# # Start-up of the first RMS norm and the first projection tiles: halved weight loads and quartered splits, sum of squares moved behind the first matmuls

A Trainium2 kernel in raw Bass, reviewed for correctness before it was run.

## The reference

~~~python
import jax, jax.numpy as jnp
from jax import lax
import numpy as np
D_MODEL = 2048
BATCH = 1
SEQ = 512
DEPTH = 1
HEAD_DIM = 64
ATTN_HEADS = 16
ATTN_KV_HEADS = 4
ATTN_GROUP = ATTN_HEADS // ATTN_KV_HEADS
ATTN_WIDTH = ATTN_HEADS * HEAD_DIM
KV_WIDTH = ATTN_KV_HEADS * HEAD_DIM
WINDOW = 128
BLOCK = 128
RWKV_HEADS = 16
RWKV_HEAD_SIZE = 64
RWKV_WIDTH = RWKV_HEADS * RWKV_HEAD_SIZE
DECAY_RANK = 64
ICLR_RANK = 64
VRES_RANK = 32
GATE_RANK = 160
SHIFT_WIDTH = 3 * RWKV_WIDTH + DECAY_RANK + ICLR_RANK + GATE_RANK
FFN_HIDDEN = -(-8 * D_MODEL // (3 * 256)) * 256
IN_SPLITS = (ATTN_WIDTH, KV_WIDTH, KV_WIDTH, SHIFT_WIDTH, D_MODEL, D_MODEL)
N_IN = sum(IN_SPLITS)
NORM_EPS = 1e-5
LNX_EPS = 64e-5
kernel_name = 'hybrid_swa_sink_alibi_rwkv7_gated_swiglu'
def split_last(t, sizes):
    idx = np.cumsum(np.array(sizes))[:-1].tolist()
    return jnp.split(t, idx, axis=-1)
def rms_norm(x, g):
    x32 = x.astype(jnp.float32)
    y = x32 * lax.rsqrt(jnp.mean(x32 * x32, axis=-1, keepdims=True) + NORM_EPS)
    return (y * g.astype(jnp.float32)).astype(x.dtype)
def token_shift_mix(p, mu):
    prev = jnp.pad(p, ((0, 0), (1, 0), (0, 0)))[:, :-1]
    return p + (prev - p) * mu
def alibi_slopes():
    return jnp.exp2(-8.0 * jnp.arange(1, ATTN_HEADS + 1, dtype=jnp.float32) / ATTN_HEADS)
def sliding_window_attention(q, k, v, sinks):
    B, T, _ = q.shape
    nb = T // BLOCK
    qb = q.reshape(B, nb, BLOCK, ATTN_KV_HEADS, ATTN_GROUP, HEAD_DIM)
    kb = k.reshape(B, nb, BLOCK, ATTN_KV_HEADS, HEAD_DIM)
    vb = v.reshape(B, nb, BLOCK, ATTN_KV_HEADS, HEAD_DIM)
    def with_prev(t):
        prev = jnp.concatenate([jnp.zeros_like(t[:, :1]), t[:, :-1]], axis=1)
        return jnp.concatenate([prev, t], axis=2)
    kw, vw = with_prev(kb), with_prev(vb)
    s = jnp.einsum('bnqkgd,bnskd->bnkgqs', qb, kw).astype(jnp.float32) * (HEAD_DIM ** -0.5)
    qi = jnp.arange(BLOCK)[:, None]
    kj = jnp.arange(2 * BLOCK)[None, :]
    dist = BLOCK + qi - kj
    kpos = (jnp.arange(nb)[:, None] - 1) * BLOCK + jnp.arange(2 * BLOCK)[None, :]
    valid = ((dist >= 0) & (dist < WINDOW))[None] & (kpos >= 0)[:, None, :]
    slopes = alibi_slopes().reshape(ATTN_KV_HEADS, ATTN_GROUP)
    s = s - slopes[:, :, None, None] * dist.astype(jnp.float32)
    s = jnp.where(valid[None, :, None, None], s, -jnp.inf)
    sink = jnp.broadcast_to(sinks.astype(jnp.float32).reshape(ATTN_KV_HEADS, ATTN_GROUP, 1, 1),
                            s.shape[:-1] + (1,))
    p = jax.nn.softmax(jnp.concatenate([s, sink], axis=-1), axis=-1)[..., :-1]
    o = jnp.einsum('bnkgqs,bnskd->bnqkgd', p.astype(v.dtype), vw)
    return o.reshape(B, T, ATTN_WIDTH)
def rwkv7_time_mix(r, k, v, dw, da, dg, decay_up, decay_bias, iclr_up, iclr_bias, gate_up,
                   k_k, k_a, r_k, lnx_w, lnx_b):
    B, T, C = r.shape
    H, N = RWKV_HEADS, RWKV_HEAD_SIZE
    f32 = jnp.float32
    w_log = -jax.nn.softplus(-(decay_bias + jnp.tanh(dw) @ decay_up).astype(f32)) - 0.5
    decay = jnp.exp(-jnp.exp(w_log))
    a = jax.nn.sigmoid((iclr_bias + da @ iclr_up).astype(f32))
    g = jax.nn.sigmoid(dg) @ gate_up
    kk = (k * k_k).astype(f32).reshape(B, T, H, N)
    kk = kk / jnp.maximum(jnp.sqrt(jnp.sum(kk * kk, axis=-1, keepdims=True)), 1e-12)
    k_mod = k.astype(f32) * (1.0 + (a - 1.0) * k_a.astype(f32))
    def heads_tm(t):
        return t.astype(f32).reshape(B, T, H, N).transpose(1, 0, 2, 3)
    def step(S, inp):
        r_t, w_t, k_t, v_t, kk_t, a_t = inp
        sa = jnp.einsum('bhij,bhj->bhi', S, -kk_t)
        S = (S * w_t[:, :, None, :] + sa[..., None] * (kk_t * a_t)[:, :, None, :]
             + v_t[..., None] * k_t[:, :, None, :])
        return S, jnp.einsum('bhij,bhj->bhi', S, r_t)
    S0 = jnp.zeros((B, H, N, N), f32)
    _, y = lax.scan(step, S0, (heads_tm(r), heads_tm(decay), heads_tm(k_mod), heads_tm(v),
                               kk.transpose(1, 0, 2, 3), heads_tm(a)))
    y = y.transpose(1, 0, 2, 3)
    mean = jnp.mean(y, axis=-1, keepdims=True)
    var = jnp.mean(jnp.square(y - mean), axis=-1, keepdims=True)
    y = ((y - mean) * lax.rsqrt(var + LNX_EPS)).reshape(B, T, C)
    y = y * lnx_w.astype(f32) + lnx_b.astype(f32)
    r4 = r.astype(f32).reshape(B, T, H, N)
    bonus = jnp.sum(r4 * k_mod.reshape(B, T, H, N) * r_k.astype(f32), axis=-1, keepdims=True)
    y = y + (bonus * v.astype(f32).reshape(B, T, H, N)).reshape(B, T, C)
    return y.astype(r.dtype) * g
def setup_inputs(seed: int = 0) -> dict:
    key = jax.random.key(seed)
    ks = jax.random.split(key, 32)
    L, D, C = DEPTH, D_MODEL, RWKV_WIDTH
    def nrm(k, shape, scale):
        return jax.random.normal(k, shape, jnp.float32) * scale
    def uni(k, shape, lo, hi):
        return jax.random.uniform(k, shape, jnp.float32, lo, hi)
    return {
        'x': nrm(ks[0], (BATCH, SEQ, D), 1.0),
        'norm_mix': 1.0 + nrm(ks[1], (L, D), 0.02),
        'norm_ffn': 1.0 + nrm(ks[2], (L, D), 0.02),
        'norm_final': 1.0 + nrm(ks[3], (D,), 0.02),
        'w_in': nrm(ks[4], (L, D, N_IN), D ** -0.5),
        'attn_sinks': nrm(ks[5], (L, ATTN_HEADS), 0.5),
        'tshift_mix': uni(ks[6], (L, SHIFT_WIDTH), 0.0, 1.0),
        'decay_up': nrm(ks[7], (L, DECAY_RANK, C), 0.1 * DECAY_RANK ** -0.5),
        'decay_bias': uni(ks[8], (L, C), -5.0, 1.0),
        'iclr_up': nrm(ks[9], (L, ICLR_RANK, C), 0.1 * ICLR_RANK ** -0.5),
        'iclr_bias': nrm(ks[10], (L, C), 0.1),
        'gate_up': nrm(ks[11], (L, GATE_RANK, C), GATE_RANK ** -0.5),
        'k_k': 0.85 + nrm(ks[12], (L, C), 0.05),
        'k_a': 1.0 + nrm(ks[13], (L, C), 0.05),
        'r_k': nrm(ks[14], (L, RWKV_HEADS, RWKV_HEAD_SIZE), 0.1),
        'lnx_w': 1.0 + nrm(ks[15], (L, C), 0.02),
        'lnx_b': nrm(ks[16], (L, C), 0.02),
        'vres_down': nrm(ks[17], (L - 1, D, VRES_RANK), D ** -0.5),
        'vres_mix': uni(ks[18], (L - 1, VRES_RANK), 0.0, 1.0),
        'vres_up': nrm(ks[19], (L - 1, VRES_RANK, C), VRES_RANK ** -0.5),
        'vres_bias': 1.0 + nrm(ks[20], (L - 1, C), 0.1),
        'w_branch_attn': nrm(ks[21], (L, ATTN_WIDTH, D), ATTN_WIDTH ** -0.5),
        'w_branch_rwkv': nrm(ks[22], (L, C, D), C ** -0.5),
        'w_out': nrm(ks[23], (L, D, D), D ** -0.5),
        'ffn_gate': nrm(ks[24], (L, D, FFN_HIDDEN), D ** -0.5),
        'ffn_up': nrm(ks[25], (L, D, FFN_HIDDEN), D ** -0.5),
        'ffn_down': nrm(ks[26], (L, FFN_HIDDEN, D), FFN_HIDDEN ** -0.5),
    }
def reference(x, norm_mix, norm_ffn, norm_final, w_in, attn_sinks, tshift_mix, decay_up,
              decay_bias, iclr_up, iclr_bias, gate_up, k_k, k_a, r_k, lnx_w, lnx_b,
              vres_down, vres_mix, vres_up, vres_bias, w_branch_attn, w_branch_rwkv, w_out,
              ffn_gate, ffn_up, ffn_down):
    v_first = None
    for l in range(DEPTH):
        h = rms_norm(x, norm_mix[l])
        p = h @ w_in[l]
        q, k_att, v_att, rw, gate_a, gate_b = split_last(p, IN_SPLITS)
        rw = token_shift_mix(rw, tshift_mix[l])
        r, k, v, dw, da, dg = split_last(
            rw, (RWKV_WIDTH, RWKV_WIDTH, RWKV_WIDTH, DECAY_RANK, ICLR_RANK, GATE_RANK))
        if l == 0:
            v_first = v
        else:
            dv = token_shift_mix(h @ vres_down[l - 1], vres_mix[l - 1])
            v = v + (v_first - v) * jax.nn.sigmoid(vres_bias[l - 1] + dv @ vres_up[l - 1])
        y_attn = sliding_window_attention(q, k_att, v_att, attn_sinks[l])
        y_rwkv = rwkv7_time_mix(r, k, v, dw, da, dg, decay_up[l], decay_bias[l], iclr_up[l],
                                iclr_bias[l], gate_up[l], k_k[l], k_a[l], r_k[l],
                                lnx_w[l], lnx_b[l])
        merged = (jax.nn.sigmoid(gate_a) * (y_attn @ w_branch_attn[l])
                  + jax.nn.sigmoid(gate_b) * (y_rwkv @ w_branch_rwkv[l]))
        x = x + merged @ w_out[l]
        h = rms_norm(x, norm_ffn[l])
        x = x + (jax.nn.silu(h @ ffn_gate[l]) * (h @ ffn_up[l])) @ ffn_down[l]
    return rms_norm(x, norm_final)
_drawn_inputs = setup_inputs
def setup_inputs(seed=0):
    import zlib
    import numpy as np
    out = dict(_drawn_inputs(seed))
    spreads = {}
    factors = {'norm_mix': 4.288,
     'norm_ffn': 13.488,
     'norm_final': 25.405,
     'attn_sinks': 154.244,
     'decay_up': 22.786,
     'iclr_up': 4.41,
     'iclr_bias': 4.307,
     'k_k': 45.403,
     'k_a': 3.442,
     'lnx_w': 64.0,
     'lnx_b': 64.0}
    for name, (base, spread) in spreads.items():
        noise = np.random.default_rng([zlib.crc32(name.encode()), seed]).standard_normal(out[name].shape)
        drawn = base * np.exp(spread * noise) if base else spread * noise
        out[name] = __import__('jax').numpy.asarray(drawn.astype(out[name].dtype))
    for name, factor in factors.items():
        out[name] = (out[name] * factor).astype(out[name].dtype)
    return out
~~~

## The kernel before

This version passed the check below.

Parts that the change does not touch are left out, as marked.

~~~python
import math
from contextlib import ExitStack
import numpy as np
import concourse.bass as bass
from concourse import mybir
P = 128
D_MODEL, T_SEQ = 2048, 512
KD = D_MODEL // P
HEADS, HD = 16, 64
KV_HEADS = 4
GROUP = HEADS // KV_HEADS
WIDTH = HEADS * HD
KV_WIDTH = KV_HEADS * HD
PAIRS = WIDTH // P
BLOCK = 128
OPERAND_ALIGN = 1024
NB = T_SEQ // BLOCK
CHUNK = 64
LEVELS = 5
HALF = P // 2
LAMBDA = math.exp(-0.5)
DECAY_RANK, ICLR_RANK, GATE_RANK = 64, 64, 160
FFN_HIDDEN = -(-8 * D_MODEL // (3 * 256)) * 256
GROUPS_F = 4
FG = FFN_HIDDEN // P // GROUPS_F
NORM_EPS, LNX_EPS = 1e-5, 64e-5
OUT_PARTS = (1, 1, 2, 4, 4, 4)
assert sum(OUT_PARTS) == KD
SLOT = KD * P
DSLOT = FG * P
STAGES = KV_HEADS // 2
ATT_TILES = 2 + GROUP
LOW0 = STAGES * ATT_TILES
N_LOW = 3
RW0 = LOW0 + N_LOW
RW_TILES = 7
MERGE0 = RW0 + PAIRS * RW_TILES
OUT0 = MERGE0 + KD
FFN0 = OUT0 + KD
FGRP = 2 * FG + KD
C_MUK, C_MUR, C_MUV, C_DB, C_IB, C_KK, C_KA, C_RK, C_LW, C_LB = range(10)
NCST = 10
UNITS = 2 * NB
ATT_FILL = ({"first": 8, "scores": 4, "probs0": 4, "probs1": 4, "out": 10},
            {"first": 8, "scores": 2, "probs0": 2, "probs1": 2, "out": 4})
FILL_TILE0 = (ATT_TILES, LOW0, RW0)
for _g in range(STAGES):
    assert (NB * (sum(ATT_FILL[_g].values()) - ATT_FILL[_g]["first"]) + ATT_FILL[_g]["first"]
            == (FILL_TILE0[_g + 1] - FILL_TILE0[_g]) * KD)
FILL = {"prep": 4, "tok": 3, "solve": 2, "level_a": 2, "level_b": 1, "join_a": 2, "join_b": 2,
        "rhs": 3, "u": 3, "state": 2, "y": 2, "center": 2}
assert (FILL["prep"] + FILL["tok"] + FILL["solve"] + LEVELS * (FILL["level_a"] + FILL["level_b"])
        + FILL["join_a"] + FILL["join_b"] + NB * (FILL["rhs"] + FILL["u"] + FILL["state"])
        + FILL["y"] + FILL["center"]) == 4 * KD
def index(i, per, off):
    return i * per + off, off % 2, i * (per // 2) + off // 2
def ffn_index(g, i, off):
    off += FFN0
    return g * FGRP + i * 2 + off, off % 2, g * (FGRP // 2) + i + off // 2
class Arena:
    def __init__(self, nc, at):
        self.nc, self.at = nc, at
    def __call__(self, name, shape, dt=mybir.dt.float32):
        size = int(np.prod(shape)) * (1 if dt == mybir.dt.uint8 else 4)
        t = self.nc.alloc_sbuf_tensor_at(name, [P] + list(shape), dt, offset=self.at)
        self.at += -(-size // 32) * 32
        return t
def build_layer(nc, xT, w_slots, w_ups, w_gu, w_down, norms, pair_cst, low_mu,
                sinks, consts, scan_lq, level_masks, att_cst, out):
    f32, f32r, u8 = mybir.dt.float32, mybir.dt.float32r, mybir.dt.uint8
    ALU, ACT = mybir.AluOpType, mybir.ActivationFunctionType
    AX = mybir.AxisListType.X
    MUL, ADD, SUB = ALU.mult, ALU.add, ALU.subtract
    V, A, PE = nc.vector, nc.scalar, nc.tensor
    gates_dram = nc.dram_tensor("gates_dram", (4 * PAIRS, P, T_SEQ), f32, kind="Internal").ap()
    y_dram = nc.dram_tensor("y_dram", (2 * PAIRS, P, T_SEQ), f32, kind="Internal").ap()
    x2_dram = nc.dram_tensor("x2_dram", (KD, P, T_SEQ), f32, kind="Internal").ap()
# ... lines 78 to 84 left out
    wlo = [keep(f"wlo{s}", [SLOT], f32r) for s in range(2)]
    H_hi = keep("H_hi", [KD, T_SEQ], f32r)
    H_lo = keep("H_lo", [KD, T_SEQ], f32r)
    front = Arena(nc, keep.at)
    low = [front(f"low{i}", [T_SEQ]) for i in range(3)]
    lowmu = front("lowmu", [3])
    rstd1 = front("rstd1", [T_SEQ])
    proj = front("proj", [T_SEQ + 1])
    tmp1 = front("tmp1", [T_SEQ])
    ups = [front(f"ups{i}", [3, P]) for i in range(2)]
    start = Arena(nc, front.at)
    X = start("X", [KD, T_SEQ])
    sq = [start(f"sq{i}", [T_SEQ]) for i in range(4)]
    sqsum = [start(f"sqsum{i}", [T_SEQ]) for i in range(2)]
    qkv = Arena(nc, front.at)
    qT = [qkv(f"qT{g}", [GROUP, T_SEQ]) for g in range(STAGES)]
    kT = [qkv(f"kT{g}", [T_SEQ]) for g in range(STAGES)]
    vT = [qkv(f"vT{g}", [T_SEQ]) for g in range(STAGES)]
    vtok = [qkv(f"vtok{g}", [NB, P]) for g in range(STAGES)]
    assert qkv.at <= start.at
    att = Arena(nc, start.at)
    pT = att("pT", [2, 2, T_SEQ])
    yatt = [att(f"yatt{g}", [GROUP, T_SEQ]) for g in range(STAGES)]
    att_const = att("att_const", [2 * BLOCK + HEADS])
    dist = att_const[:, 0:2 * BLOCK]
    slopes = att_const[:, 2 * BLOCK:2 * BLOCK + HEADS]
# ... lines 111 to 135 left out
    Y = rw("Y", [2, NB, P])
# ... lines 137 to 144 left out
    S, SA = rw("S", [P]), rw("SA", [P])
# ... lines 146 to 165 left out
    facc, fsq = fend("facc", [T_SEQ]), fend("fsq", [T_SEQ])
    assert ffn.at <= merged_end
    assert max(rw.at, att.at, early.at, late.at, fend.at) <= nc.sbuf_usable_end
    with ExitStack() as ctx:
        def sem(name):
            return ctx.enter_context(nc.semaphore(name))
        dense = [ctx.enter_context(nc.psum_tensor(f"dense{i}", [P, T_SEQ], f32)) for i in range(2)]
        R = [ctx.enter_context(nc.psum_tensor(f"work{i}", [P, T_SEQ], f32)) for i in range(6)]
        RX, RW, RP = (R[3], R[2]), R[4], (R[5], R[0])
        RL = (R[2], R[0])
        raw_loaded = [sem(f"raw_loaded{s}") for s in range(2)]
        hi_ready, lo_ready = sem("hi_ready"), sem("lo_ready")
        tile_done = sem("tile_done")
        evacuated = sem("evacuated")
        cst_loaded, att_loaded, rw_loaded = sem("cst_loaded"), sem("att_loaded"), sem("rw_loaded")
        norms_loaded = sem("norms_loaded")
        x_loaded = [sem(f"x_loaded{g}") for g in range(KD // 2)]
        sq_ready, ss_done = sem("sq_ready"), sem("ss_done")
        sq_used = [sem("sq_used_even"), sem("sq_used_odd")]
        ms_ready, rms_ready = sem("ms_ready"), sem("rms_ready")
        h_hi_ready, h_lo_ready = sem("h_hi_ready"), sem("h_lo_ready")
        low_ready, shifted = sem("low_ready"), sem("shifted")
        vt_done, vtok_ready = sem("vt_done"), sem("vtok_ready")
        scores_done, stats_ready, exp_done = sem("scores_done"), sem("stats_ready"), sem("exp_done")
        probs_ready, pt_done, pt_read = sem("probs_ready"), sem("pt_done"), sem("pt_read")
        pv_done, pv_read = sem("pv_done"), sem("pv_read")
        yatt_stored = sem("yatt_stored")
        ups_loaded = [sem(f"ups_loaded{s}") for s in range(2)]
        cp_ready, ups_done, up_read = sem("cp_ready"), sem("ups_done"), sem("up_read")
        cum_ready, exps_ready = sem("cum_ready"), sem("exps_ready")
        ksq_ready, kn_done, kn_read, kn_root = (
# ... lines 197 to 262 left out
                    self.step(self.pos // KD, self.pos % KD)
                    self.pos += 1
        block = ctx.enter_context(nc.Block())
        @block.sync
        def _(sp):
            def load(ix, src=None, cols=SLOT):
                n, s, _ = ix
                src = w_slots[n] if src is None else src
                if not (isinstance(n, int) and n < 2):
                    sp.wait_ge(lo_ready, n - 1)
                sp.dma_start(raw[s][:, 0:cols], src).then_inc(raw_loaded[s], 16)
            sp.dma_start(norm_g[:], norms).then_inc(norms_loaded, 16)
            for g in range(KD // 2):
                if g == 1:
                    load(index(0, 2, 0))
                    load(index(0, 2, 1))
                sp.dma_start(X[:, 2 * g:2 * g + 2, :],
                             xT[2 * g:2 * g + 2].rearrange("k p t -> p k t")).then_inc(x_loaded[g], 16)
            sp.dma_start(cst[:], consts).then_inc(cst_loaded, 16)
            load(index(0, 2, 2))
            sp.dma_start(lowmu[:], low_mu).then_inc(att_loaded, 16)
            sp.dma_start(att_const[:], att_cst).then_inc(att_loaded, 16)
            sp.dma_start(sink[:], sinks).then_inc(att_loaded, 16)
            for n in range(3, RW0 + 2):
                load(index(0, 2, n))
            sp.wait_ge(pv_read, STAGES * NB)
            sp.wait_ge(yatt_stored, 16 * STAGES)
            sp.dma_start(scanlq[:], scan_lq).then_inc(rw_loaded, 16)
            sp.dma_start(masks_f32, level_masks).then_inc(rw_loaded, 16)
            sp.dma_start(cp_all[:], pair_cst).then_inc(rw_loaded, 16)
            for p in range(PAIRS):
# ... lines 294 to 338 left out
            for t in range(1, 5):
                for u in range(2):
                    load(ffn_index(0, t, u), w_gu[t * 2 + u])
                if t == 1:
                    sp.wait_ge(tile_done, FFN0)
                m = slice(4 * (t - 1), 4 * t)
                sp.dma_start(resid[:, m, :], x2_dram[m].rearrange("k p t -> p k t")
# ... lines 346 to 357 left out
                sp.wait_ge(out_ready, m + count)
                sp.dma_start(out[m:m + count].rearrange("k p t -> p k t"), resid[:, m:m + count, :]
                             ).then_inc(out_stored, 16)
                m += count
            sp.wait_ge(out_stored, 16 * len(OUT_PARTS))
        @block.gpsimd
        def _(pool):
            def low_part(ix, cols=SLOT):
                n, s, _ = ix
                pool.wait_ge(hi_ready, n + 1)
                nc.gpsimd.tensor_tensor(wlo[s][:, 0:cols], raw[s][:, 0:cols],
                                        whi[s][:, 0:cols].bitcast(f32), SUB).then_inc(lo_ready, 1)
            pool.wait_ge(lo_ready, 1)
            low_part(index(0, 2, 1))
            nc.gpsimd.memset(sqsum[1][:], 0.0)
            for k in range(1, KD, 2):
                pool.wait_ge(sq_ready, k + 1)
                nc.gpsimd.drain()
                nc.gpsimd.tensor_tensor(sqsum[1][:], sqsum[1][:], sq[k % 4][:], ADD
                                        ).then_inc(sq_used[1], 1)
            low_part(index(0, 2, 2))
            with pool.Fori(1, MERGE0 // 2) as i:
                for u in range(2):
                    low_part(index(i, 2, 1 + u))
            assert MERGE0 % 2
            low_part(index(0, 2, MERGE0))
            low_part(index(0, 2, MERGE0 + 1))
            for k in range(PAIRS):
                pool.wait_ge(yb_hi, k + 1)
                nc.gpsimd.tensor_tensor(H_lo[:, k, :], ystage[:, k, :], H_hi[:, k, :].bitcast(f32), SUB
                                        ).then_inc(attn_lo, 1)
            with pool.Fori(1, (FFN0 - MERGE0) // 2) as i:
                for u in range(2):
# ... lines 391 to 399 left out
        def _(act):
# ... lines 401 to 403 left out
            act.sem_inc(y_stored, 16)
            for s in range(2):
                act.sem_inc(gate_stored[s], 16)
                act.sem_inc(x2_stored[s], 16)
            def copy(dst, src, scale=1.0):
                return A.activation(dst, src, ACT.Copy, scale=scale)
            def split(ix, cols=SLOT):
                n, s, h = ix
                act.wait_ge(raw_loaded[s], h * 16 + 16)
                if not (isinstance(n, int) and n < 2):
                    act.wait_ge(tile_done, n - 1)
                copy(whi[s][:, 0:cols], raw[s][:, 0:cols]).then_inc(hi_ready, 1)
            act.wait_ge(norms_loaded, 16)
            def hi_part(k):
                act.wait_ge(x_loaded[k // 2], 16)
                copy(H_hi[:, k, :], X[:, k, :], norm_g[:, 0, k:k + 1]).then_inc(h_hi_ready, 1)
            def square(k):
                if k >= 4:
                    act.wait_ge(sq_used[k % 2], k // 2 - 1)
                A.activation(sq[k % 4][:], X[:, k, :], ACT.Square).then_inc(sq_ready, 1)
            hi_part(0)
            hi_part(1)
            split(index(0, 2, 0))
            square(0)
            square(1)
            split(index(0, 2, 1))
            for k in range(2, KD):
                hi_part(k)
                square(k)
            act.wait_ge(tile_done, 1)
            copy(kT[0][:], dense[0][:]).then_inc(evacuated, 1)
            split(index(0, 2, 2))
            act.wait_ge(tile_done, 2)
            copy(vT[0][:], dense[1][:]).then_inc(evacuated, 1)
            act.wait_ge(ms_ready, 1)
            A.activation(rstd1[:], rstd1[:], ACT.Sqrt).then_inc(rms_ready, 1)
            for n in range(1, ATT_TILES):
                split(index(0, 2, n + 2))
            for g in range(STAGES):
                def next_tile(tile, k):
                    if k == KD - 1:
                        split(index(0, 2, FILL_TILE0[g] + tile + 2))
                fill = Fill(next_tile, ATT_FILL[g])
                def exps(d, e):
                    W = 2 * (g * NB + d) + e
                    act.wait_ge(stats_ready, W + 1)
                    for h in range(GROUP):
                        p_h = probs[W % 4][:, h, first_key(d):2 * BLOCK]
                        A.activation(p_h, p_h, ACT.Exp,
# ... lines 453 to 455 left out
                def turned(d, e):
                    act.wait_ge(pt_done, 2 * (g * NB + d) + e + 5)
                    if d:
                        copy(pT[:, e, 0, :], R[5][:])
                    copy(pT[:, e, 1, :], R[0][:]).then_inc(pt_read, 1)
                act.wait_ge(vt_done, g + 1)
                copy(vtok[g][:], by_block(R[0][:])).then_inc(vtok_ready, 1)
                for e in range(2):
                    exps(0, e)
                fill("first")
                for d in range(NB):
                    D = g * NB + d
# ... lines 468 to 487 left out
            for i in range(PAIRS // 2):
                for u in range(2):
                    p = i * 2 + u
                    c = cp[u]
                    def front_tile(j):
                        split(index(i, 2 * RW_TILES, RW0 + u * RW_TILES + j + 2))
                    def gate_step(tile, k):
# ... lines 495 to 510 left out
                    A.activation(icl[:], R[1][:], ACT.Sigmoid, bias=c[:, C_IB:C_IB + 1]
                                 ).then_inc(up_read, 1)
                    copy(gbuf[:], R[2][:]).then_inc(up_read, 1)
                    act.wait_ge(cum_ready, p + 1)
                    A.activation(a_in[:], csum[:], ACT.Exp, scale=-LAMBDA)
# ... lines 516 to 519 left out
                    act.wait_ge(kn_read, p + 1)
                    A.activation(tmp1[:], tmp1[:], ACT.Sqrt).then_inc(kn_root, 1)
                    front_tile(2)
                    fill("prep")
                    for bank, dst, count in ((R[1], btok, 1), (R[2], ktok, 2), (R[0], vtk, 3)):
                        act.wait_ge(tok_done, p * 3 + count)
                        copy(dst[:], by_block(bank[:])).then_inc(tok_read, 1)
                    fill("tok")
                    for w in range(2 * NB):
                        act.wait_ge(g_read, p * (2 * NB) + w + 1)
                        copy(Lt[:, w % 2, w // 2, :], g_bank(w)[:, 0:P]).then_inc(l_read, 1)
                    fill("solve")
                    for e in range(2):
# ... lines 533 to 537 left out
                    act.wait_ge(lv_done, p + 1)
                    copy(lv[:], by_block(R[1][:])).then_inc(lv_read, 1)
                    for level in range(LEVELS):
                        act.wait_ge(w1_done, p * LEVELS + level + 1)
                        copy(W1[:], R_half(RW)).then_inc(w1_read, 1)
                        act.wait_ge(x_done, p * LEVELS + level + 1)
                        for e in range(2):
# ... lines 545 to 548 left out
                    act.wait_ge(join_w_done, p + 1)
                    copy(join_w, R[4][0:CHUNK, :]).then_inc(join_w_read, 1)
                    act.wait_ge(join_x_done, p + 1)
                    copy(join_x, R[3][0:CHUNK, :]).then_inc(join_x_read, 1)
                    fill("join_a")
                    fill("join_b")
                    for t in range(NB):
                        if t + 1 < NB:
                            act.wait_ge(s_ready, p * NB + t + 1)
                            copy(SA[:], S[:], carry[:, t:t + 1]).then_inc(sa_ready, 1)
                        act.wait_ge(m2_done, p * NB + t + 1)
                        copy(utok[:, t, :], R[3][:, 0:P]).then_inc(u_ready, 1)
                        if t:
                            fill("u")
# ... lines 563 to 566 left out
                    act.wait_ge(y_done, p + 1)
                    copy(csum[:], R[5][:]).then_inc(y_ready, 1)
                    fill("y")
                    act.wait_ge(cen_done, p + 1)
                    copy(kkbuf[:], R[0][:])
                    A.activation(tmp1[:], R[0][:], ACT.Square).then_inc(cen_read, 1)
                    fill("center")
                    act.wait_ge(var_read, p + 2)
                    A.activation(tmp2[:], tmp2[:], ACT.Sqrt).then_inc(var_root, 1)
            act.wait_ge(tile_done, MERGE0)
            for k in range(KD - 1):
                act.wait_ge(ystage_loaded[k // 2], 16)
                copy(H_hi[:, k, :], ystage[:, k, :]).then_inc(yb_hi, 1)
            act.wait_ge(y_fin, PAIRS)
            copy(H_hi[:, KD - 1, :], bonus[:]).then_inc(yb_hi, 1)
            with act.Fori(0, KD // 2) as i:
                for u in range(2):
                    m = i * 2 + u
                    split(index(i, 2, MERGE0 + u + 2))
                    act.wait_ge(mrg_ready, m + 1)
                    copy(tile_of(M_hi, m), mrg[u][:]).then_inc(m_hi_ready, 1)
            with act.Fori(0, KD // 2) as i:
                for u in range(2):
# ... lines 590 to 593 left out
                    act.wait_ge(acc_ready, m + 1)
                    A.activation(sqx[:], x2[u][:], ACT.Square).then_inc(x2sq_ready, 1)
                    copy(tile_of(H_hi, m), x2[u][:], norm_g[:, 1, bass.ds(m, 1)]).then_inc(x2_hi, 1)
            act.wait_ge(ms2_ready, 1)
            A.activation(rstd[:], rstd[:], ACT.Sqrt).then_inc(rms2_ready, 1)
            def hidden(g, t, cols):
                for u in range(2):
# ... lines 601 to 605 left out
                    if u == 1:
                        act.wait_ge(hid_ready, hn + 1)
                        copy(tile_of(G_hi, t), hid[:]).then_inc(g_hi_ready, 1)
            def last_square(m):
                act.wait_ge(fin_ready, m + 1)
                act.wait_ge(acc_ready, m + KD + 1)
                A.activation(fsq[:], tile_of(resid, m), ACT.Square).then_inc(fsq_ready, 1)
            def hidden_tiles(g):
                with act.Fori(0, FG - 1) as t:
# ... lines 615 to 627 left out
                    last_square(i * 2 + u)
            for m in (KD - 2, KD - 1):
                last_square(m)
            act.wait_ge(ms2_ready, 2)
            A.activation(rstd[:], rstd[:], ACT.Sqrt).then_inc(rms2_ready, 1)
        @block.vector
        def _(dve):
            dve.sem_inc(var_read, 1)
            dve.sem_inc(bank_read, 2)
            dve.sem_inc(acc_ready, 1)
            def fence():
                V.drain()
            V.memset(proj[:, 0:1], 0.0)
            dve.wait_ge(norms_loaded, 16)
            V.memset(sqsum[0][:], 0.0)
            for k in range(KD):
                dve.wait_ge(h_hi_ready, k + 1)
                V.scalar_tensor_tensor(H_lo[:, k, :], X[:, k, :], norm_g[:, 0, k:k + 1],
                                       H_hi[:, k, :].bitcast(f32), MUL, SUB).then_inc(h_lo_ready, 1)
                if k == 1:
                    dve.wait_ge(hi_ready, 1)
                    V.tensor_tensor(wlo[0][:], raw[0][:], whi[0][:].bitcast(f32), SUB
                                    ).then_inc(lo_ready, 1)
                if k % 2:
                    dve.wait_ge(sq_ready, k)
                    fence()
                    V.tensor_tensor(sqsum[0][:], sqsum[0][:], sq[(k - 1) % 4][:], ADD
                                    ).then_inc(sq_used[0], 1)
            dve.wait_ge(ss_done, 1)
            V.tensor_scalar(rstd1[:], R[0][:], 1.0 / D_MODEL, NORM_EPS, MUL, ADD).then_inc(ms_ready, 1)
            dve.wait_ge(rms_ready, 1)
            V.reciprocal(rstd1[:], rstd1[:])
            fence()
            dve.wait_ge(evacuated, 4)
            V.tensor_tensor(kT[0][:], kT[0][:], rstd1[:], MUL)
            V.tensor_tensor(vT[0][:], vT[0][:], rstd1[:], MUL)
            def evacuate(dst, n, s):
                dve.wait_ge(tile_done, n + 1)
                V.tensor_tensor(dst, rstd1[:], dense[s][:], MUL).then_inc(evacuated, 1)
            def evacuate_qkv(g, j):
                n = g * ATT_TILES + j
# ... lines 669 to 672 left out
                else:
                    dve.wait_ge(tile_done, n + 1)
                    V.scalar_tensor_tensor(qT[g][:, j - 2, :], dense[n % 2][:], HD ** -0.5, rstd1[:],
                                           MUL, MUL).then_inc(evacuated, 1)
            def shift(dst, mu, scratch=tmp1):
                fence()
                cur, prev = proj[:, 1:T_SEQ + 1], proj[:, 0:T_SEQ]
                V.tensor_tensor(scratch[:], prev, cur, SUB)
                fence()
                V.scalar_tensor_tensor(dst, scratch[:], mu, cur, MUL, ADD).then_inc(shifted, 1)
            for j in range(2, ATT_TILES):
                evacuate_qkv(0, j)
            dve.wait_ge(att_loaded, 48)
            for g in range(STAGES):
# ... lines 687 to 695 left out
                def stats(d, e):
                    D = g * NB + d
                    W = 2 * D + e
# ... lines 699 to 715 left out
                    V.tensor_scalar(negmax[s][:], rowmax[s][:], -1.0, None, MUL)
                    V.tensor_tensor(sinkexp[s][:], sinks_e, rowmax[s][:], SUB).then_inc(stats_ready, 1)
                def normalise(d, e):
                    W = 2 * (g * NB + d) + e
# ... lines 720 to 750 left out
            for i in range(PAIRS // 2):
                for u in range(2):
# ... lines 753 to 764 left out
                    V.tensor_copy(c[:], tile_of(cp_all, p))
                    V.drain().then_inc(cp_ready, 1)
                    evacuate(proj[:, 1:T_SEQ + 1], n0, s0)
                    shift(kbuf[:], col(C_MUK))
                    fence()
                    V.tensor_scalar(kkbuf[:], kbuf[:], col(C_KK), None, MUL)
                    fence()
                    V.tensor_tensor(tmp1[:], kkbuf[:], kkbuf[:], MUL).then_inc(ksq_ready, 1)
                    dve.wait_ge(up_read, p * 3 + 3)
                    V.tensor_tensor_scan(csum[:], scan_mask, grow[:], 0.0, MUL, ADD)
# ... lines 775 to 781 left out
                    V.tensor_tensor(carry[:, 0:NB - 1].unsqueeze(2),
                                    by_block(csum[:])[:, 0:NB - 1, P - 1:P],
                                    middle[:, 1:NB].unsqueeze(2), ADD)
                    V.tensor_tensor(zn, by_block(csum[:]), by_block(grow[:]), SUB).then_inc(cum_ready, 1)
                    V.tensor_scalar(tmp2[:], icl[:], 1.0, col(C_KA), SUB, MUL)
                    fence()
# ... lines 788 to 793 left out
                    dve.wait_ge(kn_done, p + 1)
                    V.tensor_scalar(tmp1[:], R[3][:], 1e-24, None, ALU.max).then_inc(kn_read, 1)
                    fence()
                    V.tensor_tensor(q, by_block(rbuf[:]), by_block(a_in[:]), MUL)
# ... lines 798 to 805 left out
                    fence()
                    V.tensor_tensor(icl[:], tmp1[:], grow[:], MUL).then_inc(prep_ready, 1)
                    evacuate(proj[:, 1:T_SEQ + 1], n0 + 2, s0)
                    shift(vbuf[:], col(C_MUV))
# ... lines 810 to 869 left out
                    dve.wait_ge(var_done, p + 1)
                    V.tensor_scalar(tmp2[:], R[1][:], LNX_EPS, None, ADD).then_inc(var_read, 1)
                    dve.wait_ge(var_root, p + 1)
                    V.reciprocal(tmp1[:], tmp2[:])
# ... lines 874 to 881 left out
            for k in range(PAIRS, KD):
                dve.wait_ge(yb_hi, k + 1)
                V.tensor_tensor(H_lo[:, k, :], ystage[:, k, :] if k < KD - 1 else bonus[:],
                                H_hi[:, k, :].bitcast(f32), SUB).then_inc(rwkv_lo, 1)
            with dve.Fori(0, KD // 2) as i:
                for u in range(2):
# ... lines 888 to 891 left out
                    V.tensor_tensor(mtmp[:], gin[u][:, 0, :], a_bank[:], MUL)
                    dve.wait_ge(tile_done, m + MERGE0 + 1)
                    V.tensor_tensor(mrg[u][:], gin[u][:, 1, :], b_bank[:], MUL).then_inc(merge_read, 1)
                    fence()
                    V.tensor_tensor(mrg[u][:], mrg[u][:], mtmp[:], ADD).then_inc(mrg_ready, 1)
                    dve.wait_ge(m_hi_ready, m + 1)
                    V.tensor_tensor(tile_of(M_lo, m), mrg[u][:], tile_of(M_hi, m).bitcast(f32), SUB
                                    ).then_inc(m_lo_ready, 1)
            V.memset(sqacc[:], 0.0)
            with dve.Fori(0, KD // 2) as i:
                for u in range(2):
# ... lines 903 to 905 left out
                    dve.wait_ge(x2_stored[u], i * 16 + 16)
                    dve.wait_ge(tile_done, m + OUT0 + 1)
                    V.tensor_tensor(x2[u][:], xin[u][:], bank[:], ADD).then_inc(bank_read, 1)
                    V.drain().then_inc(x2_ready, 1)
                    dve.wait_ge(x2sq_ready, m + 1)
                    V.tensor_tensor(sqacc[:], sqacc[:], sqx[:], ADD).then_inc(acc_ready, 1)
                    dve.wait_ge(x2_hi, m + 1)
                    V.scalar_tensor_tensor(tile_of(H_lo, m), x2[u][:], norm_g[:, 1, bass.ds(m, 1)],
                                           tile_of(H_hi, m).bitcast(f32), MUL, SUB
                                           ).then_inc(x2_lo, 1)
            dve.wait_ge(ss2_done, 1)
            V.tensor_scalar(rstd[:], R[2][:], 1.0 / D_MODEL, NORM_EPS, MUL, ADD).then_inc(ms2_ready, 1)
            dve.wait_ge(rms2_ready, 1)
            V.reciprocal(rstd[:], rstd[:])
            fence()
            def hidden_tiles(g):
                with dve.Fori(0, FG) as t:
                    n, s, _ = ffn_index(g, t, 0)
                    hn = g * FG + t
                    dve.wait_ge(tile_done, n + 1)
                    V.tensor_tensor(gate_n[:], rstd[:], dense[s][:], MUL).then_inc(bank_read, 1)
                    V.drain().then_inc(gate_n_ready, 1)
                    dve.wait_ge(tile_done, n + 2)
                    V.tensor_tensor(hid[:], rstd[:], dense[1 - s][:], MUL).then_inc(bank_read, 1)
                    fence()
                    dve.wait_ge(silu_ready, hn + 1)
# ... lines 932 to 935 left out
            def down_tile(g, i, u):
                n, s, _ = ffn_index(g, i, 2 * FG + u)
                m = i * 2 + u
                dve.wait_ge(tile_done, n + 1)
                V.tensor_tensor(tile_of(resid, m), tile_of(resid, m), dense[s][:], ADD
                                ).then_inc(bank_read, 1)
# ... lines 942 to 949 left out
            fence()
            def last_down(i, u, add=True):
                down_tile(GROUPS_F - 1, i, u)
                V.drain().then_inc(fin_ready, 1)
                if add:
                    dve.wait_ge(fsq_ready, i * 2 + u + 1)
                    V.tensor_tensor(facc[:], facc[:], fsq[:], ADD).then_inc(acc_ready, 1)
            with dve.Fori(0, KD // 2 - 1) as i:
                for u in range(2):
# ... lines 959 to 961 left out
            dve.wait_ge(ss2_done, 2)
            V.tensor_scalar(rstd[:], R[2][:], 1.0 / D_MODEL, NORM_EPS, MUL, ADD).then_inc(ms2_ready, 1)
            dve.wait_ge(rms2_ready, 2)
            V.reciprocal(rstd[:], rstd[:])
# ... lines 966 to 970 left out
        def _(pe):
            pe.sem_inc(pt_done, 4)
            pe.sem_inc(ups_done, 2)
            def steps(s, bank, ks, first, last, hi=H_hi, lo=H_lo, w0=0):
                for k in ks:
                    wk = slice((k - w0) * P, (k - w0 + 1) * P)
                    PE.matmul(bank[:], whi[s][:, wk], hi[:, k, :], start=(k == first), stop=False)
                    PE.matmul(bank[:], whi[s][:, wk], lo[:, k, :], start=False, stop=False)
                    done = PE.matmul(bank[:], wlo[s][:, wk], hi[:, k, :], start=False, stop=(k == last))
                return done
            def front_tile(ix):
                n, s, _ = ix
                pe.wait_ge(lo_ready, n + 1)
                pe.wait_ge(evacuated, n + 1)
                steps(s, dense[s], range(KD), 0, KD - 1).then_inc(tile_done, 1)
            ahead, together = 4, 9
            order = [(0, k) for k in range(ahead)]
            for k in range(together):
                order += [(1, k), (0, k + ahead)]
            order += [(0, k) for k in range(together + ahead, KD)]
            order += [(1, k) for k in range(together, KD)]
            for s, k in order:
                if k == 0:
                    pe.wait_ge(lo_ready, s + 1)
                if s == 0:
                    pe.wait_ge(h_lo_ready, k + 1)
                done = steps(s, dense[s], [k], 0, KD - 1)
                if k == KD - 1:
                    done.then_inc(tile_done, 1)
            pe.wait_ge(cst_loaded, 16)
            for j in range(2):
                pe.wait_ge(sq_used[j], KD // 2)
                done = PE.matmul(R[0][:], ones, sqsum[j][:], start=(j == 0), stop=(j == 1))
            done.then_inc(ss_done, 1)
            for n in range(2, ATT_TILES):
                front_tile(index(0, 2, n))
            for g in range(STAGES):
                def next_tile(tile, k):
                    n, s, _ = index(0, 2, FILL_TILE0[g] + tile)
                    if k == 0:
                        pe.wait_ge(lo_ready, n + 1)
                        pe.wait_ge(evacuated, n + 1)
                    done = steps(s, dense[s], [k], 0, KD - 1)
                    if k == KD - 1:
                        done.then_inc(tile_done, 1)
                fill = Fill(next_tile, ATT_FILL[g])
                def scores(d):
# ... lines 1018 to 1028 left out
                def turn(d, e):
                    W = 2 * (g * NB + d) + e
# ... lines 1031 to 1038 left out
                    done.then_inc(pt_done, 1)
                pe.wait_ge(evacuated, (g + 1) * ATT_TILES + 2)
                scores(0)
                pe.wait_ge(pt_read, g * UNITS + 1)
# ... lines 1043 to 1046 left out
                for d in range(NB):
                    D = g * NB + d
# ... lines 1049 to 1067 left out
            for i in range(PAIRS // 2):
                for u in range(2):
# ... lines 1070 to 1072 left out
                    def gate_step(tile, k):
                        n, s, _ = tile_ix(3 + tile)
                        if k == 0:
                            pe.wait_ge(lo_ready, n + 1)
                            pe.wait_ge(evacuated, n + 1)
                        done = steps(s, dense[s], [k], 0, KD - 1)
                        if k == KD - 1:
                            done.then_inc(tile_done, 1)
                    fill = Fill(gate_step)
                    front_tile(tile_ix(0))
# ... lines 1083 to 1095 left out
                    pe.wait_ge(ksq_ready, p + 1)
                    PE.matmul(R[3][:], head_ones, tmp1[:], start=True, stop=True).then_inc(kn_done, 1)
                    front_tile(tile_ix(2))
                    fill("prep")
                    pe.wait_ge(prep_ready, p + 1)
                    PE.matmul(R[3][:], head_ones, tmp2[:], start=True, stop=True).then_inc(bonus_done, 1)
                    for bank, src in ((R[1], icl), (R[2], kap), (R[0], vbuf)):
                        if src is vbuf:
# ... lines 1104 to 1111 left out
                    for t in range(NB):
                        for e in range(2):
# ... lines 1114 to 1120 left out
                            PE.matmul(bank[:, 2 * P:4 * P], kap[heads[e], tok], both,
                                      start=True, stop=True).then_inc(g_done, 1)
                    fill("solve")
                    pe.wait_ge(g_read, (p + 1) * (2 * NB))
# ... lines 1125 to 1199 left out
                    for t in range(NB):
# ... lines 1201 to 1213 left out
                        if t + 1 < NB:
                            PE.matmul(R[4][:, 0:P], btok[:, t, :], utok[:, t, :],
                                      start=True, stop=False)
                            PE.matmul(R[4][:, 0:P], ktok[:, t, :], vtk[:, t, :],
                                      start=False, stop=True).then_inc(m3_done, 1)
                        for e in range(2):
                            PE.matmul(R[5][heads[e], t * P:(t + 1) * P], utok[:, t, heads[e]],
# ... lines 1221 to 1230 left out
                    pe.wait_ge(y_ready, p + 1)
                    PE.matmul(R[0][:], head_center, csum[:], start=True, stop=True).then_inc(cen_done, 1)
                    fill("center")
                    pe.wait_ge(cen_read, p + 2)
# ... lines 1235 to 1329 left out
def kernel(**inputs):
# ... lines 1331 to 1379 left out
    args = {n: nc.dram_tensor(n, v.shape, mybir.dt.from_np(v.dtype), kind="ExternalInput").ap()
            for n, v in arrays.items()}
    out = nc.dram_tensor("out", (KD, P, T_SEQ), mybir.dt.float32, kind="ExternalOutput").ap()
# ... lines 1383 to 1386 left out
~~~

## The change

The change lets TensorE start sooner by cutting the first two weight tiles into quarters. Each half is loaded, and each quarter split into high and low parts and multiplied, as its piece arrives, counted by `first_raw` (first halves), `first_hi` and `first_lo` (quarters 0 to 2). The squares for the first norm leave the critical path: ScalarE computes them after the activation splits, through five rotating `sq` buffers, and VectorE adds them into a single `sqsum`. GpSimd drops out of the start-up, tile 2 runs before the sum-of-squares matmul, and a small early copy warms ScalarE.

~~~diff
--- before.py
+++ after.py
@@ -27,8 +27,9 @@
 OUT_PARTS = (1, 1, 2, 4, 4, 4)
 assert sum(OUT_PARTS) == KD
 SLOT = KD * P
 DSLOT = FG * P
+QUARTER = SLOT // 4
 STAGES = KV_HEADS // 2
 ATT_TILES = 2 + GROUP
 LOW0 = STAGES * ATT_TILES
 N_LOW = 3
@@ -53,8 +54,10 @@
         + FILL["join_a"] + FILL["join_b"] + NB * (FILL["rhs"] + FILL["u"] + FILL["state"])
         + FILL["y"] + FILL["center"]) == 4 * KD
 def index(i, per, off):
     return i * per + off, off % 2, i * (per // 2) + off // 2
+def first_piece(s, q):
+    return 2 * q + s + 1 if q < 2 else 5 + s
 def ffn_index(g, i, off):
     off += FFN0
     return g * FGRP + i * 2 + off, off % 2, g * (FGRP // 2) + i + off // 2
 class Arena:
@@ -93,10 +96,10 @@
     tmp1 = front("tmp1", [T_SEQ])
     ups = [front(f"ups{i}", [3, P]) for i in range(2)]
     start = Arena(nc, front.at)
     X = start("X", [KD, T_SEQ])
-    sq = [start(f"sq{i}", [T_SEQ]) for i in range(4)]
-    sqsum = [start(f"sqsum{i}", [T_SEQ]) for i in range(2)]
+    sq = [start(f"sq{i}", [T_SEQ]) for i in range(5)]
+    sqsum = start("sqsum", [T_SEQ])
     qkv = Arena(nc, front.at)
     qT = [qkv(f"qT{g}", [GROUP, T_SEQ]) for g in range(STAGES)]
     kT = [qkv(f"kT{g}", [T_SEQ]) for g in range(STAGES)]
     vT = [qkv(f"vT{g}", [T_SEQ]) for g in range(STAGES)]
@@ -174,15 +177,17 @@
         RX, RW, RP = (R[3], R[2]), R[4], (R[5], R[0])
         RL = (R[2], R[0])
         raw_loaded = [sem(f"raw_loaded{s}") for s in range(2)]
         hi_ready, lo_ready = sem("hi_ready"), sem("lo_ready")
+        first_raw = [sem(f"first_raw{s}") for s in range(2)]
+        first_hi, first_lo, warm = sem("first_hi"), sem("first_lo"), sem("warm")
         tile_done = sem("tile_done")
         evacuated = sem("evacuated")
         cst_loaded, att_loaded, rw_loaded = sem("cst_loaded"), sem("att_loaded"), sem("rw_loaded")
         norms_loaded = sem("norms_loaded")
         x_loaded = [sem(f"x_loaded{g}") for g in range(KD // 2)]
         sq_ready, ss_done = sem("sq_ready"), sem("ss_done")
-        sq_used = [sem("sq_used_even"), sem("sq_used_odd")]
+        sq_used = sem("sq_used")
         ms_ready, rms_ready = sem("ms_ready"), sem("rms_ready")
         h_hi_ready, h_lo_ready = sem("h_hi_ready"), sem("h_lo_ready")
         low_ready, shifted = sem("low_ready"), sem("shifted")
         vt_done, vtok_ready = sem("vt_done"), sem("vtok_ready")
@@ -271,14 +276,17 @@
                 if not (isinstance(n, int) and n < 2):
                     sp.wait_ge(lo_ready, n - 1)
                 sp.dma_start(raw[s][:, 0:cols], src).then_inc(raw_loaded[s], 16)
             sp.dma_start(norm_g[:], norms).then_inc(norms_loaded, 16)
+            half = SLOT // 2
             for g in range(KD // 2):
-                if g == 1:
-                    load(index(0, 2, 0))
-                    load(index(0, 2, 1))
                 sp.dma_start(X[:, 2 * g:2 * g + 2, :],
                              xT[2 * g:2 * g + 2].rearrange("k p t -> p k t")).then_inc(x_loaded[g], 16)
+                if g < 2:
+                    sp.dma_start(raw[g][:, 0:half], w_slots[g][:, 0:half]).then_inc(first_raw[g], 16)
+                if g in (3, 5):
+                    s = (g - 3) // 2
+                    sp.dma_start(raw[s][:, half:SLOT], w_slots[s][:, half:SLOT]).then_inc(raw_loaded[s], 16)
             sp.dma_start(cst[:], consts).then_inc(cst_loaded, 16)
             load(index(0, 2, 2))
             sp.dma_start(lowmu[:], low_mu).then_inc(att_loaded, 16)
             sp.dma_start(att_const[:], att_cst).then_inc(att_loaded, 16)
@@ -366,17 +374,9 @@
                 n, s, _ = ix
                 pool.wait_ge(hi_ready, n + 1)
                 nc.gpsimd.tensor_tensor(wlo[s][:, 0:cols], raw[s][:, 0:cols],
                                         whi[s][:, 0:cols].bitcast(f32), SUB).then_inc(lo_ready, 1)
-            pool.wait_ge(lo_ready, 1)
-            low_part(index(0, 2, 1))
-            nc.gpsimd.memset(sqsum[1][:], 0.0)
-            for k in range(1, KD, 2):
-                pool.wait_ge(sq_ready, k + 1)
-                nc.gpsimd.drain()
-                nc.gpsimd.tensor_tensor(sqsum[1][:], sqsum[1][:], sq[k % 4][:], ADD
-                                        ).then_inc(sq_used[1], 1)
-            low_part(index(0, 2, 2))
+            pool.wait_ge(lo_ready, 3)
             with pool.Fori(1, MERGE0 // 2) as i:
                 for u in range(2):
                     low_part(index(i, 2, 1 + u))
             assert MERGE0 % 2
@@ -412,33 +412,44 @@
                 act.wait_ge(raw_loaded[s], h * 16 + 16)
                 if not (isinstance(n, int) and n < 2):
                     act.wait_ge(tile_done, n - 1)
                 copy(whi[s][:, 0:cols], raw[s][:, 0:cols]).then_inc(hi_ready, 1)
+            act.wait_ge(warm, 1)
+            copy(tmp1[:, 0:1], proj[:, 0:1])
             act.wait_ge(norms_loaded, 16)
             def hi_part(k):
                 act.wait_ge(x_loaded[k // 2], 16)
                 copy(H_hi[:, k, :], X[:, k, :], norm_g[:, 0, k:k + 1]).then_inc(h_hi_ready, 1)
             def square(k):
-                if k >= 4:
-                    act.wait_ge(sq_used[k % 2], k // 2 - 1)
-                A.activation(sq[k % 4][:], X[:, k, :], ACT.Square).then_inc(sq_ready, 1)
-            hi_part(0)
-            hi_part(1)
-            split(index(0, 2, 0))
-            square(0)
-            square(1)
-            split(index(0, 2, 1))
-            for k in range(2, KD):
-                hi_part(k)
+                if k >= 5:
+                    act.wait_ge(sq_used, k - 4)
+                A.activation(sq[k % 5][:], X[:, k, :], ACT.Square).then_inc(sq_ready, 1)
+            def first_split(s, q):
+                if q % 2 == 0:
+                    act.wait_ge((first_raw, raw_loaded)[q // 2][s], 16)
+                at = slice(q * QUARTER, (q + 1) * QUARTER)
+                copy(whi[s][:, at], raw[s][:, at]).then_inc(first_hi if q < 3 else hi_ready, 1)
+            for q in range(4):
+                first_split(0, q)
+                for k in range(4 * q, 4 * q + 4):
+                    hi_part(k)
+                if q < 2:
+                    first_split(1, q)
+            for q in (2, 3):
+                first_split(1, q)
+            for k in range(6):
                 square(k)
+            split(index(0, 2, 2))
             act.wait_ge(tile_done, 1)
             copy(kT[0][:], dense[0][:]).then_inc(evacuated, 1)
-            split(index(0, 2, 2))
+            for k in range(6, KD):
+                square(k)
+            split(index(0, 2, 3))
             act.wait_ge(tile_done, 2)
             copy(vT[0][:], dense[1][:]).then_inc(evacuated, 1)
             act.wait_ge(ms_ready, 1)
             A.activation(rstd1[:], rstd1[:], ACT.Sqrt).then_inc(rms_ready, 1)
-            for n in range(1, ATT_TILES):
+            for n in range(2, ATT_TILES):
                 split(index(0, 2, n + 2))
             for g in range(STAGES):
                 def next_tile(tile, k):
                     if k == KD - 1:
@@ -636,24 +647,39 @@
             dve.sem_inc(bank_read, 2)
             dve.sem_inc(acc_ready, 1)
             def fence():
                 V.drain()
-            V.memset(proj[:, 0:1], 0.0)
+            V.memset(proj[:, 0:1], 0.0).then_inc(warm, 1)
             dve.wait_ge(norms_loaded, 16)
-            V.memset(sqsum[0][:], 0.0)
-            for k in range(KD):
-                dve.wait_ge(h_hi_ready, k + 1)
-                V.scalar_tensor_tensor(H_lo[:, k, :], X[:, k, :], norm_g[:, 0, k:k + 1],
-                                       H_hi[:, k, :].bitcast(f32), MUL, SUB).then_inc(h_lo_ready, 1)
-                if k == 1:
-                    dve.wait_ge(hi_ready, 1)
-                    V.tensor_tensor(wlo[0][:], raw[0][:], whi[0][:].bitcast(f32), SUB
-                                    ).then_inc(lo_ready, 1)
-                if k % 2:
-                    dve.wait_ge(sq_ready, k)
-                    fence()
-                    V.tensor_tensor(sqsum[0][:], sqsum[0][:], sq[(k - 1) % 4][:], ADD
-                                    ).then_inc(sq_used[0], 1)
+            V.memset(sqsum[:], 0.0)
+            def first_low(s, q):
+                if q < 3:
+                    dve.wait_ge(first_hi, first_piece(s, q))
+                else:
+                    dve.wait_ge(hi_ready, s + 1)
+                at = slice(q * QUARTER, (q + 1) * QUARTER)
+                V.tensor_tensor(wlo[s][:, at], raw[s][:, at], whi[s][:, at].bitcast(f32), SUB
+                                ).then_inc(first_lo if q < 3 else lo_ready, 1)
+            def add_square(k):
+                dve.wait_ge(sq_ready, k + 1)
+                fence()
+                V.tensor_tensor(sqsum[:], sqsum[:], sq[k % 5][:], ADD).then_inc(sq_used, 1)
+            for q in range(4):
+                first_low(0, q)
+                for k in range(4 * q, 4 * q + 4):
+                    dve.wait_ge(h_hi_ready, k + 1)
+                    V.scalar_tensor_tensor(H_lo[:, k, :], X[:, k, :], norm_g[:, 0, k:k + 1],
+                                           H_hi[:, k, :].bitcast(f32), MUL, SUB).then_inc(h_lo_ready, 1)
+                if q < 2:
+                    first_low(1, q)
+            for q in (2, 3):
+                first_low(1, q)
+            for k in range(6):
+                add_square(k)
+            dve.wait_ge(hi_ready, 3)
+            V.tensor_tensor(wlo[0][:], raw[0][:], whi[0][:].bitcast(f32), SUB).then_inc(lo_ready, 1)
+            for k in range(6, KD):
+                add_square(k)
             dve.wait_ge(ss_done, 1)
             V.tensor_scalar(rstd1[:], R[0][:], 1.0 / D_MODEL, NORM_EPS, MUL, ADD).then_inc(ms_ready, 1)
             dve.wait_ge(rms_ready, 1)
             V.reciprocal(rstd1[:], rstd1[:])
@@ -982,28 +1008,30 @@
                 n, s, _ = ix
                 pe.wait_ge(lo_ready, n + 1)
                 pe.wait_ge(evacuated, n + 1)
                 steps(s, dense[s], range(KD), 0, KD - 1).then_inc(tile_done, 1)
-            ahead, together = 4, 9
-            order = [(0, k) for k in range(ahead)]
-            for k in range(together):
-                order += [(1, k), (0, k + ahead)]
-            order += [(0, k) for k in range(together + ahead, KD)]
-            order += [(1, k) for k in range(together, KD)]
-            for s, k in order:
-                if k == 0:
+            def first_steps(s, q):
+                if q < 3:
+                    pe.wait_ge(first_lo, first_piece(s, q))
+                else:
                     pe.wait_ge(lo_ready, s + 1)
-                if s == 0:
-                    pe.wait_ge(h_lo_ready, k + 1)
-                done = steps(s, dense[s], [k], 0, KD - 1)
-                if k == KD - 1:
-                    done.then_inc(tile_done, 1)
+                for k in range(4 * q, 4 * q + 4):
+                    if s == 0:
+                        pe.wait_ge(h_lo_ready, k + 1)
+                    done = steps(s, dense[s], [k], 0, KD - 1)
+                    if k == KD - 1:
+                        done.then_inc(tile_done, 1)
+            for q in range(4):
+                first_steps(0, q)
+                if q < 2:
+                    first_steps(1, q)
+            for q in (2, 3):
+                first_steps(1, q)
+            front_tile(index(0, 2, 2))
             pe.wait_ge(cst_loaded, 16)
-            for j in range(2):
-                pe.wait_ge(sq_used[j], KD // 2)
-                done = PE.matmul(R[0][:], ones, sqsum[j][:], start=(j == 0), stop=(j == 1))
-            done.then_inc(ss_done, 1)
-            for n in range(2, ATT_TILES):
+            pe.wait_ge(sq_used, KD)
+            PE.matmul(R[0][:], ones, sqsum[:], start=True, stop=True).then_inc(ss_done, 1)
+            for n in range(3, ATT_TILES):
                 front_tile(index(0, 2, n))
             for g in range(STAGES):
                 def next_tile(tile, k):
                     n, s, _ = index(0, 2, FILL_TILE0[g] + tile)
~~~

## The check

The check is the build for the chip, then a run in the instruction-level simulator with its race detector on. The run must end, and the outputs must be finite and agree with the reference within bounds. The ways it can end:

A. it passes
B. a data race: two accesses to the same memory (SBUF, PSUM or DRAM) that nothing orders, a PSUM bank conflict among them
C. a semaphore race: a wait that different increments can meet, or an increment or clear that is not ordered with a wait and can change what the wait sees
D. deadlock or hang: instructions wait on each other for ever, whether the build finds the cycle, the simulator stops, or the run times out
E. NaN or inf turns up in an output or on the way
F. wrong values: finite, but they differ from the reference by more than the check allows
G. a read of memory that was never written or still holds another tile's data, or an access out of bounds
H. the build refuses the kernel: no space, an operand or instruction that the hardware rules do not allow, or a check of the builder such as low-precision accumulation
I. the chip stops the program with an error

## The review, before the run

**Least trusted place: ScalarE's `kT[0]` copy among the squares.** `X` and `qkv` both start at `front.at`.
- `X` tile k lies at k × 2 KiB per partition.
- `qT[0]` and `qT[1]` take 2 × 4 × 2 KiB = 16 KiB, so `kT[0]` starts at 16 KiB. That is exactly `X[:, 8, :]`. By the same count `vT[0]` is `X[:, 10, :]`.

The old ScalarE order ran every `square(k)` before `copy(kT[0][:], dense[0][:])`. The new order is squares 0–5, `split(index(0, 2, 2))`, the `kT[0]` copy, then `for k in range(6, KD): square(k)`. `square(8)` therefore reads `X[:, 8, :]` after the copy has overwritten it.

**Does anything order that write and read?** The copy increments `evacuated`, and ScalarE never waits on it here. `square(8)` waits for `sq_used >= 4`, which is `add_square(3)`. That depends only on squares issued before the copy. Nor is there a drain on ScalarE between them; only `square(6)` and `square(7)` intervene.

The kernel treats a same-engine read after write as needing a drain. VectorE calls `fence()` before every `sqsum` add, even with other instructions in between, and the old GpSimd loop called `drain()`. The Trainium skill's Vector engine page says queue order does not make such a read safe, and reports stale reads for a ScalarE result too. A detector with this rule reports a ScalarE write against a ScalarE read of the same bytes.

**If the detector trusts program order, the values are wrong.** `kT[0]` at that point is unnormalised, with `norm_mix` near 4.288, so its variance is about 18.4. The mean square becomes about 15/16 + 18.4/16 ≈ 2.1 instead of 1. `rstd1` falls to roughly 0.69 of its value, and every projection is scaled by it.

**Other uses of X.** `hi_part(8)` and the `H_lo` read of tile 8 precede `tile_done` 1 through `h_lo_ready`. `vT[0]` is written after all squares have been issued, and `square(15)` waits for `sq_used >= 11`, which is `add_square(10)` and shows `square(10)` done. `qT[0]` is written after `ss_done`, hence after all squares. These are safe.

**Piece counts.** ScalarE and VectorE both go (0,0), (1,0), (0,1), (1,1), (0,2), (1,2). `first_piece` gives 1, 2, 3, 4, 5, 6, which matches. Quarter 3 uses `hi_ready` and `lo_ready` 1 and 2. Safe.

**Loads.** Quarters 0–1 wait on `first_raw[s]` at 16, and quarters 2–3 on `raw_loaded[s]` at 16. Tiles 2 and 3 then wait on 32. Their loads wait on `lo_ready` 1 and 2, after the last reads of `raw[s]`. Safe.

**`wlo`, `whi` and `lo_ready`.** Tile 2's split waits for `tile_done` 1, and VectorE's low part waits for `hi_ready` 3, so tile 0's matmuls are finished. GpSimd waits for `lo_ready` 3 and starts at `index(1, 2, 1)`, which is n = 3 and needs `hi_ready` 4. No count is skipped or doubled.

**`sq` ring.** Five buffers; `square(k)` waits for `sq_used >= k - 4`, which is `add_square(k - 5)`. Safe. Five plus one tiles occupy the same space as four plus two.

**Deadlock.** Tile 2 on TensorE needs `lo_ready` 3 and the `kT[0]` evacuation. Neither needs `ss_done`. `sq_used` reaches 16 without it, then `ss_done`, `ms_ready` and `rms_ready` follow. No cycle.

**PSUM.** `dense[0]` and `dense[1]` are separate banks with one open group each. Tile 2 waits for the `dense[0]` evacuation. `R[0]` takes one complete start/stop matmul. Safe.

**Warm-up copy.** It reads `proj[:, 0:1]` after `warm` and writes `tmp1[:, 0:1]`. VectorE reuses `tmp1` only after later ScalarE increments. Safe.

Chances: A 2%, B 69%, C 1%, D 1%, E 1%, F 24%, G 1%, H 1%, I 0%.
Forecast: B.

## The result

The version failed with a data race.

~~~text
RaceCondition: Single-core race (core 0)
READ(X_68) without proper synchronization with prior op WRITE(kT0_77) which is Activation instruction #33, but this READ is only synchronized with Activation instructions through #29.
Prior Instruction I-825 : ACT Activation wait:S[tile_done]>=1 out=[dt.float32@kT0_77_set:[[512, 128], [1, 512]]] in=[dt.float32@dense0_set:[[512, 128], [1, 512]], 0, 1, 0] func=ActivationFunctionType.Copy  update:S[evacuated]++1
Current Instruction I-831 : ACT Activation wait:S[sq_used]>=4 out=[dt.float32@sq3_72_set:[[512, 128], [1, 512]]] in=[dt.float32@X_68_set+4096:[[8192, 128], [1, 512]], 0, 1, 0] func=ActivationFunctionType.Square  update:S[sq_ready]++1
~~~

## The repair

A later version passed the same check. Against the failing version:

~~~diff
--- before.py
+++ after.py
@@ -95,23 +95,23 @@
     proj = front("proj", [T_SEQ + 1])
     tmp1 = front("tmp1", [T_SEQ])
     ups = [front(f"ups{i}", [3, P]) for i in range(2)]
     start = Arena(nc, front.at)
     X = start("X", [KD, T_SEQ])
     sq = [start(f"sq{i}", [T_SEQ]) for i in range(5)]
     sqsum = start("sqsum", [T_SEQ])
     qkv = Arena(nc, front.at)
     qT = [qkv(f"qT{g}", [GROUP, T_SEQ]) for g in range(STAGES)]
-    kT = [qkv(f"kT{g}", [T_SEQ]) for g in range(STAGES)]
-    vT = [qkv(f"vT{g}", [T_SEQ]) for g in range(STAGES)]
     vtok = [qkv(f"vtok{g}", [NB, P]) for g in range(STAGES)]
     assert qkv.at <= start.at
     att = Arena(nc, start.at)
+    kT = [att(f"kT{g}", [T_SEQ]) for g in range(STAGES)]
+    vT = [att(f"vT{g}", [T_SEQ]) for g in range(STAGES)]
     pT = att("pT", [2, 2, T_SEQ])
     yatt = [att(f"yatt{g}", [GROUP, T_SEQ]) for g in range(STAGES)]
     att_const = att("att_const", [2 * BLOCK + HEADS])
     dist = att_const[:, 0:2 * BLOCK]
     slopes = att_const[:, 2 * BLOCK:2 * BLOCK + HEADS]
     sink = att("sink", [HEADS])
     rowmax, negmax, rowsum, sinkexp, rowinv = (
         [att(f"{n}{i}", [GROUP]) for i in range(4)]
         for n in ("rowmax", "negmax", "rowsum", "sinkexp", "rowinv"))
~~~

## Which parts matter

Each of these was run through the same check:

- only the part of the repair at lines 109 to 109 (from `pT = att("pT", [2, 2, T_SEQ])`) of the failing version: passed the check

## Why

**The fault.** Two arenas begin at the same address: `start = Arena(nc, front.at)` and `qkv = Arena(nc, front.at)`.
- `X` puts tile k at k × 2 KiB per partition.
- In `qkv`, `qT[0]` and `qT[1]` take GROUP × T_SEQ × 4 bytes = 8 KiB each. `kT[0]` therefore begins at 16 KiB, exactly on `X[:, 8, :]`.

The overlap existed before the change and was harmless then. ScalarE issued every `square(k)` before `copy(kT[0][:], dense[0][:])`, and the `sq_used` waits of the last squares showed `square(8)` complete, so `X[:, 8, :]` was finished with when `kT[0]` was written.

The change splits the squares around that copy. The new ScalarE order is squares 0 to 5, `split(index(0, 2, 2))`, the `kT[0]` copy, then `for k in range(6, KD): square(k)`. `square(8)` now reads `X[:, 8, :]` after the copy has written over it.

**The message.**
- `X_68_set+4096` is 8 × 512 elements, so the read is tile 8. Its output `sq3` is `sq[8 % 5]`, and its wait `sq_used>=4` is `k - 4`.
- Counting ScalarE activations from 1: the warm-up copy is 1, the eight `first_split` and sixteen `hi_part` instructions are 2 to 25, squares 0 to 5 are 26 to 31, the split of tile 2 is 32, and the `kT[0]` copy is 33. That is the #33 of the message.
- `sq_used>=4` is met by `add_square(3)`, which waited for `sq_ready` 4 from `square(3)`, activation 29. That is the #29.

Every ScalarE instruction behind the reader's waits was issued before the copy. The detector does not count program order on ScalarE as order for this read.

Only `square(8)` is hit. `X[:, 9, :]` is `kT[1]`, written in a later stage. `X[:, 10, :]` is `vT[0]`, whose copy is issued after all the squares, the last of which waited for `sq_used >= 11` and so for `square(10)`.

**More than a missing wait.** A wait that made the copy finish before `square(8)` would answer the message and still leave it squaring `kT[0]`. Those values are unnormalised, with variance near 4.288² ≈ 18.4. The mean square would become about 15/16 + 18.4/16 ≈ 2.1 instead of about 1, and `rstd1` about 0.69 of its value (arithmetic, not run). The needed cure is separate storage, or the read before the write.

**The repair.** The lines that matter are the two added before `pT`: `kT = [att(f"kT{g}", [T_SEQ]) for g in range(STAGES)]` and the same for `vT`. `att` begins at `start.at`, past `X`, the five `sq` buffers and `sqsum`. The copy no longer touches bytes that a square still reads. This removes the conflict itself and the wrong sum with it, so it is a cure.

Those lines alone passed the check. With them alone, the old `qkv` definitions still take space, but the Python names are rebound to the new tensors. Deleting the old lines is therefore not needed for correctness. It frees 8 KiB of `qkv` and moves `vtok` down onto the bytes of `X` tiles 8 and 9.

**Not settled.** No run moved `kT` without `vT`. By the order above `vT[0]` was not in conflict, so moving `kT` alone should be enough (not run). Moving the `kT[0]` copy back behind all the squares should also remove the fault, at the price of holding back tile 2 on TensorE (not run). The simulator stopped at the race, so the size of the output error was never shown.

## On a chip

Yes, by the code: ScalarE issues the copy into the bytes of `X[:, 8, :]` before `square(8)`, and the Trainium skill's page "PSUM — Partial Sum Buffer" states that its queue is strict FIFO. With two squares between them, the read would most likely get `kT[0]` values and make `rstd1` too small, giving wrong numbers without an error. No chip run is shown, and even a late write would leave the result to timing.

## The review in hindsight

The review named the fault, the pair of instructions and the letter. The deciding step was laying the two arenas out in bytes ("That is exactly `X[:, 8, :]`") and then comparing the old and new ScalarE order around the `kT[0]` copy. Tracing `sq_used >= 4` back to `add_square(3)` showed that the wait reaches only squares issued before the copy, which is what the message says.

Its reasoning for B over F was that the kernel drains before same-engine reads of fresh results and that ScalarE had no drain here. That held.

One flaw: it cites the skill's stale-read measurement as support but omits that the same page says one intervening VectorE operation removed the effect. Here two squares intervene, so that measurement does not show a stale read in this case. The missing wait and the missing drain supported the forecast without it.

## What to carry to other kernels

When work is moved later in an engine's order, list every buffer it still reads and work out in bytes which tensors of other arenas overlap it. An overlay that was safe because the last reader came first becomes a fault when a new tenant's write slips in front of that reader. A ring's wait covers only work ordered before the increment that meets it, so trace it to the instruction behind that increment. If a late read must see the old contents, a wait after the overwriting write cannot help; give the new tensor its own bytes, or keep the read first and check that the write is ordered after it.
